# A change to a kernel

A Trainium2 kernel in raw Bass. Each change is traced through the code before it is run; then its result is given, and at the end why.

## The inputs

From the reference program:

~~~python
D_MODEL = 1024
BATCH = 1
SEQ = 512
DEPTH = 2
GRID_W = 64
CTX_LEN = 256
N_MIXERS = 4
RMS_EPS = 1e-6
D_FF = 4 * D_MODEL
GA_HEAD_DIM = 128
GA_N_HEADS = D_MODEL // GA_HEAD_DIM
GA_N_KV = 2
GA_GROUP = GA_N_HEADS // GA_N_KV
ROPE_THETA = 10000.0
Q_BLOCK = 128
HY_ORDER = 2
HY_SHORT = 3
HY_FILTER_HIDDEN = 64
HY_BANDS = 16
HY_EMB = 1 + 2 * HY_BANDS
HY_DECAY_SHORT = 0.3
HY_DECAY_LONG = 1.5
HY_TARGET = 1e-2
SSM_D_INNER = 2 * D_MODEL
SSM_HEAD_DIM = 64
SSM_N_HEADS = SSM_D_INNER // SSM_HEAD_DIM
SSM_GROUPS = 4
SSM_D_STATE = 128
SSM_CONV = 3
SSM_CHUNK = 128
SSM_GN = SSM_GROUPS * SSM_D_STATE
SSM_IN_DIM = 2 * SSM_D_INNER + 2 * SSM_GN + 2 * SSM_N_HEADS
NA_HEAD_DIM = 64
NA_N_HEADS = D_MODEL // NA_HEAD_DIM
NA_KH = 8
NA_KW = 16
kernel_name = 'hybrid_dit_interleaved_prefix_ctx'
~~~

The reference program's inputs, by name, type and shape:

~~~text
x: float32 [1, 512, 1024]
c: float32 [1, 1024]
ctx: float32 [1, 256, 1024]
c_ctx: float32 [1024]
ada_w: float32 [2, 1024, 6144]
ada_b: float32 [2, 6144]
norm_g: float32 [2, 4, 1024]
mlp_w1: float32 [2, 1024, 4096]
mlp_w2: float32 [2, 4096, 1024]
ga_w_in: float32 [1, 1024, 1536]
ga_q_gain: float32 [1, 128]
ga_k_gain: float32 [1, 128]
ga_w_out: float32 [1, 1024, 1024]
hy_w_in: float32 [1, 1024, 3072]
hy_conv_w: float32 [1, 3, 3072]
hy_conv_b: float32 [1, 3072]
hy_f_w1: float32 [1, 33, 64]
hy_f_b1: float32 [1, 64]
hy_f_w2: float32 [1, 64, 64]
hy_f_b2: float32 [1, 64]
hy_f_w3: float32 [1, 64, 4096]
hy_f_freq: float32 [1, 2, 64]
hy_skip: float32 [1, 2, 1024]
hy_w_out: float32 [1, 1024, 1024]
ssm_w_in: float32 [0, 1024, 5184]
ssm_conv_w: float32 [0, 3, 3072]
ssm_conv_b: float32 [0, 3072]
ssm_dt_bias: float32 [0, 2, 32]
ssm_a_log: float32 [0, 2, 32]
ssm_d: float32 [0, 32]
ssm_norm_g: float32 [0, 2048]
ssm_w_out: float32 [0, 2048, 1024]
na_w_in: float32 [0, 1024, 3072]
na_rpb: float32 [0, 16, 15, 31]
na_w_out: float32 [0, 1024, 1024]
~~~

## The kernel

This version passes the check below. Parts that the changes do not touch are left out, as marked.

~~~python
import math
from contextlib import ExitStack
import concourse.bass as bass
import concourse.mybir as mybir
import numpy as np
F32 = mybir.dt.float32
F32R = mybir.dt.float32r
ALU = mybir.AluOpType
ACT = mybir.ActivationFunctionType
AX = mybir.AxisListType
P = 128
D = 1024
KC = D // P
NT = 512
# ... lines 15 to 21 left out
QT = NT // P
# ... lines 23 to 26 left out
QUARTERS = 4
# ... lines 28 to 30 left out
UNIT_K = [QKV_ORDER.index(NH + g) for g in range(NKV)]
UNIT_V = [QKV_ORDER.index(NH + NKV + g) for g in range(NKV)]
OUT_UNITS = 8
MLP_UNITS = QUARTERS * 16
# ... lines 35 to 38 left out
U_HY = U_MLP0 + MLP_UNITS
# ... lines 40 to 44 left out
ADA_RING = 4
ADA_HEAD = 8
ADA_OUT = 24
ADA_ATT = 8
ADA_QUARTER = 16
ADA_ROWS = 80
C_G, C_AB, C_QG, C_KG = 0, 64, 160, 161
C_CW, C_CB, C_SK, C_F = 162, 234, 258, 274
NCOLS = 280
CE, CO, SE, SO, CEI, SEI = range(6)
# ... lines 55 to 58 left out
def build(nc, xT, ctxT, cT, cols, wpack, ahead, apack, fw1, fw2, fw3, featsT, decay, tables, consts, ropes, fdram, out):
    with ExitStack() as ctx:
        def sb(name, shape, dt=F32, stack=ctx):
            return stack.enter_context(nc.sbuf_tensor(name, shape, dt))
        def sem(name):
            return ctx.enter_context(nc.semaphore(name))
# ... lines 65 to 67 left out
        whi = sb("whi", [P, 4, D], F32R)
        wlo = sb("wlo", [P, 4, D], F32R)
        araw = sb("araw", [P, 2, D])
        x = sb("x", [P, KC, NT])
        hhi = sb("hhi", [P, KC, NT], F32R)
        hlo = sb("hlo", [P, KC, NT], F32R)
        ghi = sb("ghi", [P, KC, NT], F32R)
        glo = sb("glo", [P, KC, NT], F32R)
# ... lines 76 to 78 left out
        S = sb("scratch", [P, 12, NT])
        cst = sb("consts", [P, 2, P])
        col = sb("cols", [P, NCOLS])
# ... lines 82 to 89 left out
        asum = sb("asum", [P, ADA_QUARTER])
        qg = sb("qg", [P, 1])
        rq = sb("rq", [P, NH * QT])
        bmax = sb("bmax", [P, 2])
# ... lines 94 to 100 stand in the diff
        y = S[:, 0:KC, :]
        with ExitStack() as area:
            thi = sb("thi", [P, 6, NT], F32R, area)
# ... lines 104 to 123 left out
        with ExitStack() as area:
# ... lines 125 to 128 left out
            es = sb("es", [P, 4, NT], F32, area)
        with ExitStack() as area:
            sb("below2", [P, 12 * NT], F32, area)
            amore = sb("amore", [P, ADA_RING - 2, D], F32, area)
            crow1 = sb("crow1", [P, D], F32, area)
        AB = ctx.enter_context(nc.psum_tensor("bank01", [P, 2, NT], F32))
        B2 = ctx.enter_context(nc.psum_tensor("bank2", [P, NT], F32))
        B3 = ctx.enter_context(nc.psum_tensor("bank3", [P, NT], F32))
        SC = ctx.enter_context(nc.psum_tensor("bank45", [P, 2, NT], F32))
        SD = ctx.enter_context(nc.psum_tensor("bank67", [P, 2, NT], F32))
# ... lines 139 to 151 left out
        arow_in = [sem(f"arow_in{n}") for n in range(ADA_RING)]
# ... lines 153 to 157 left out
        root_done = sem("root_done")
# ... lines 159 to 164 left out
        xrow_done = sem("xrow_done")
        x_out = sem("x_out")
        first_hi = sem("first_hi")
# ... lines 168 to 173 stand in the diff
        relu_done = sem("relu_done")
        hi_done = sem("hi_done")
        lo_done = sem("lo_done")
        unit_done = sem("unit_done")
        evac_done = sem("evac_done")
# ... lines 179 to 181 left out
        ahead_in = [sem(f"ahead_in{n}") for n in range(ADA_RING)]
# ... lines 183 to 194 left out
        thi_done = sem("thi_done")
# ... lines 196 to 217 left out
        scaled_done = sem("scaled_done")
        x_done = sem("x_done")
        ht_done = sem("ht_done")
        hhi_done = sem("hhi_done")
        h_done = sem("h_done")
# ... lines 223 to 248 left out
        g_full = sem("g_full")
        ghi_done = sem("ghi_done")
        g_done = sem("g_done")
        centre_done = sem("centre_done")
        tap_done = sem("tap_done")
# ... lines 254 to 265 left out
        conv_done = sem("conv_done")
# ... lines 267 to 320 left out
        UNIT_RAW = (es[:, 0, :], tap2[:, 0, :])
        UNIT_TAPS = (es[:, 1, :], tap2[:, 1, :])
        SPEC = (S[:, 10, :], es[:, 2, :], S[:, 11, :], S[:, 8, :])
        XC, XC_, XS, XS_ = (S[:, 8 + n, :] for n in range(4))
        def jobs_of(t):
            return [(n, job) for n, job in enumerate(JOBS) if job[0] == t]
        NQ = NH * QT
# ... lines 328 to 338 stand in the diff
            at = 48 * BOUND[b][4] + BOUND[b][5]
            return mods[:, at:at + KC]
        FCOL = {n: C_F + n for n in range(4)}
        def f(ap):
            return ap.bitcast(F32)
# ... lines 344 to 346 left out
        def filter_weights(q, rows, tile=fs):
            at = 4 * (q % 2) + q // 2
# ... lines 349 to 363 left out
        def gcol(l, n, j):
            return gain[:, l, n, j:j + 1]
        def shift(l, t, j, v=0):
            return mods[:, 96 * v + 48 * l + t + j:96 * v + 48 * l + t + j + 1]
# ... lines 368 to 389 left out
        def _(sp):
# ... lines 391 to 446 left out
            def load_row(r, k, used=None, early=False):
                if used is not None:
                    sp.wait_ge(arow_done, used)
                sp.dma_start(arow_slot(k, early), apack[r]).then_inc(arow_in[k], 16)
            for r in range(ADA_ATT):
                load_row(r, r % ADA_RING, r - ADA_RING + 1 if r >= ADA_RING else None, True)
            for r in range(ADA_ATT, ADA_ATT + ADA_RING):
                if r == ADA_ATT + 2:
                    sp.wait_ge(olo_done, NQ // 2)
                load_row(r, r % ADA_RING, r - ADA_RING + 1)
            for j in range(OUT_UNITS):
                u = U_OUT0 + 5 + j
                load_unit(u, u % 2)
# ... lines 460 to 471 stand in the diff
            load_units(U_HY + 5, UNITS)
            for i in range(X_GROUPS):
                sp.wait_ge(x_done, 3 * X_GROUPS + i + 1)
# ... lines 475 to 480 left out
        def _(pool):
# ... lines 482 to 490 left out
            def x_add(i):
# ... lines 492 to 494 left out
                TTP(XSQ[0], XSQ[0], XSQ[i + 1], ALU.add).then_inc(xadd_done, 1)
# ... lines 496 to 568 left out
        def _(act):
            own = Own(act, own_act)
            A = nc.scalar.activation
            def prep(u, s, r):
                act.wait_ge(raw_in[r], (u - r) * 8 + 16)
                if not isinstance(u, int) or u >= 4:
                    act.wait_ge(unit_done, u - 3)
                A(whi[:, s, :], raw[:, r, :], ACT.Copy).then_inc(hi_done, 1)
# ... lines 577 to 688 left out
            for t in range(QKV_UNITS + 2):
# ... lines 690 to 696 left out
                for n, (_, ps, w, r, key, hi, lo) in jobs_of(t - 1):
                    act.wait_ge(job_ss, n + 1)
                    if key:
                        dst = root_of(n)
                    else:
                        h, w = UNIT_Q.index(t - 1), QT
                        dst = rq[:, h * QT:(h + 1) * QT]
# ... lines 704 to 758 left out
            A(crow1[:, :], crow, ACT.Copy).then_inc(crow_done, 1)
# ... lines 760 to 764 left out
            def out_units(u0, b):
# ... lines 766 to 769 left out
                for j in range(OUT_UNITS):
                    u = u0 + j
                    prep(u + AHEAD, (j + AHEAD) % 4, (j + AHEAD) % 2)
                    act.wait_ge(unit_done, u + 1)
                    y_square(b, j, AB[:, j % 2, :])
                    A(y[:, j, :], AB[:, j % 2, :], ACT.Copy, scale=gcol(b // 2, 1, j)).then_inc(evac_done, 1)
                    if b == 0 and j in (1, 3, 5):
                        third = j // 2
                        act.wait_ge(table2_in, 16 * (third + 1))
                        A(t2hi[:, 2 * third:2 * third + 2, :], S[:, 8:10, :], ACT.Copy).then_inc(thi_done, 1)
            def roots(m):
                act.wait_ge(col_done, m + 1)
                A(nroot[:, :], B2[:, 0:QT], ACT.Sqrt, scale=1.0 / D, bias=epst[:, 0:1]).then_inc(root_done, 1)
            def boundary(b):
# ... lines 784 to 796 stand in the diff
                        x_square(i)
                    for j in range(2 * i, 2 * i + 2):
# ... lines 799 to 838 stand in the diff
                    if first and j == 0:
                        act.wait_ge(unit_done, u0 + FIRST)
                    A(ghi[:, j, :], S[:, 10 + j % 2, :], ACT.Copy).then_inc(ghi_done, 1)
# ... lines 842 to 844 left out
                for j in range(8):
# ... lines 846 to 848 left out
                    if last:
                        act.wait_ge(evac_done, u + 1)
                        y_square(2 * l + 1, j, y[:, j, :])
                        act.wait_ge(ysq_done, KC * (2 * l + 1) + j + 1)
                        A(y[:, j, :], y[:, j, :], ACT.Copy, scale=gcol(l, 3, j)).then_inc(yg_done, 1)
            out_units(U_OUT0, 0)
            boundary(0)
            quarter(0, 0, first=True)
            with act.Fori(1, QUARTERS - 1) as q:
# ... lines 858 to 885 stand in the diff
                    A(zhi[:, tt, :], SCD[tt // 2][:, tt % 2, :], ACT.Copy).then_inc(zhi_done, 1)
            def skip(k):
                o, c = STAGES[k]
                for j in range(4 * c, 4 * c + 4):
                    A(y[:, j, :], y[:, j, :], ACT.Copy,
                      scale=col[:, C_SK + 8 * o + j:C_SK + 8 * o + j + 1]).then_inc(skip_done, 1)
            def odd_halves(m):
# ... lines 893 to 895 left out
                A(S[:, 9, :], SC[:, 1, :], ACT.Copy).then_inc(odd_done, 1)
                A(S[:, 10, :], SD[:, 1, :], ACT.Copy).then_inc(odd_done, 1)
            def spectrum_hi(m):
                if m % 2 == 0 and m:
                    act.wait_ge(inv_done, 2 * m)
# ... lines 901 to 914 stand in the diff
                    spectrum_hi(0)
                    hy_prep(6)
                    odd_halves(1)
                else:
                    hy_prep(n - 1)
                    skip(k)
                    hy_prep(n)
                    odd_halves(2 * k)
                    hy_prep(n + 1)
# ... lines 924 to 931 left out
            def z3_his(j):
                A(ghi[:, j, :], y[:, j, :], ACT.Copy).then_inc(z3_hi, 1)
            hy_prep(20)
            act.wait_ge(inv_done, 16)
            for i in range(4):
# ... lines 937 to 939 left out
                act.wait_ge(tap_done, 21 + i)
# ... lines 941 to 952 left out
        def _(dve):
            own = Own(dve, own_dve)
            TT = nc.vector.tensor_tensor
            STT = nc.vector.scalar_tensor_tensor
            TS = nc.vector.tensor_scalar
            def prep(u, s, r):
                dve.wait_ge(hi_done, u + 1)
                TT(wlo[:, s, :], raw[:, r, :], f(whi[:, s, :]), ALU.subtract).then_inc(lo_done, 1)
# ... lines 961 to 978 left out
            def modulation(b):
# ... lines 980 to 989 left out
                def scaled(dst, m, g, v=0):
                    at = 96 * v + 48 * l + 8 * m
                    return STT(dst, mods[:, at:at + 8], 1.0, col[:, C_G + 8 * g:C_G + 8 * g + 8], ALU.add, ALU.mult)
                def gated(m, n):
                    at = 48 * l + 8 * m
# ... lines 995 to 1030 left out
            def weight_sums(q):
                at = 4 * (q % 2) + q // 2
# ... lines 1033 to 1193 left out
            for n in range(NQ + 6):
                m = n - 2
                if 0 <= m < NQ:
# ... lines 1197 to 1200 left out
                    TS(PROB[m % 2], PROB[m % 2], rinv[:, m % 2:m % 2 + 1], None, ALU.mult).then_inc(p_done, 1)
                m = n - 3
                if 0 <= m < NQ:
                    dve.wait_ge(phi_done, m + 1)
                    at = slice((m % 2) * P, (m % 2 + 1) * P)
                    TT(plo[:, m // 2 % 2, :, at], turned(m).rearrange("p (b c) -> p b c", b=KT),
                       f(phi[:, m // 2 % 2, :, at]), ALU.subtract).then_inc(plo_done, 1)
# ... lines 1208 to 1215 left out
                if n < NQ and n % 4 == 3:
# ... lines 1217 to 1219 left out
                    ada_row(r % ADA_RING, r // ADA_RING + 1, mods[:, 16 + r:17 + r], True)
            def inverse(m):
                dve.wait_ge(root_done, m + 1)
                nc.vector.reciprocal(nroot[:, :], nroot[:, :]).then_inc(inverse_done, 1)
            def boundary(b):
                lo_, no_, ls, ts = BOUND[b][2:]
                if b < 3:
# ... lines 1227 to 1232 stand in the diff
                    dve.wait_ge(evac_done, (U_OUT0, U_OUT1)[b // 2] + KC)
                dve.wait_ge(row_done, b + 1)
# ... lines 1235 to 1258 stand in the diff
                    return
# ... lines 1260 to 1305 stand in the diff
                rows = 0 if l else ADA_QUARTER if not last else ADA_ROWS - ADA_OUT - (QUARTERS - 1) * ADA_QUARTER
                def modulate(s):
# ... lines 1308 to 1317 stand in the diff
                for j in range(8):
                    u = u0 + 8 + j
                    if not last or u + AHEAD < UNITS:
                        prep(u + AHEAD, (j + AHEAD) % 4, (j + AHEAD) % 2)
                    dve.wait_ge(unit_done, u + 1)
                    if first:
                        nc.vector.tensor_copy(y[:, j, :], AB[:, j % 2, :]).then_inc(evac_done, 1)
                    else:
                        if j == 0:
                            dve.wait_ge(evac_done, u0)
                        TT(y[:, j, :], y[:, j, :], AB[:, j % 2, :], ALU.add).then_inc(evac_done, 1)
                    modulate(8 + j)
                if rows:
                    dve.wait_ge(arow_done, ADA_OUT + ADA_QUARTER * q + rows)
                    at = 40 + ADA_QUARTER * q
                    TT(mods[:, bass.ds(at, rows)], asum[:, 0:rows],
                       col[:, bass.ds(C_AB + at, rows)], ALU.add).then_inc(bias_done, 1)
                    dve.wait_ge(bias_done, q + 1)
            modulation(1)
            dve.wait_ge(lo_done, U_OUT0 + AHEAD)
            dve.wait_ge(crow_done, 3)
            for j in range(OUT_UNITS):
# ... lines 1340 to 1342 left out
                if j in (1, 3, 5):
                    third = j // 2
                    at = slice(2 * third, 2 * third + 2)
                    dve.wait_ge(thi_done, 2 + third)
                    TT(t2lo[:, at, :], S[:, 8:10, :], f(t2hi[:, at, :]), ALU.subtract).then_inc(tlo_done, 1)
            modulation(2)
            boundary(0)
            quarter(0, 0, first=True)
            modulation(3)
            with dve.Fori(1, QUARTERS - 1) as q:
                quarter(0, q)
# ... lines 1354 to 1371 stand in the diff
            def hy_unit(n):
                taps(n)
                if n >= KC:
                    gate(n)
            def spectrum_sums(m):
# ... lines 1377 to 1379 left out
                c = own.mark(TT(XC, SC[:, 0, :], XC_, ALU.add))
# ... lines 1381 to 1403 left out
            def spectrum_ends(m):
                e2, e3 = es[:, 2, :], es[:, 3, :]
                TT(SPEC[0], e2, e3, ALU.add).then_inc(spec_full, 1)
                TT(SPEC[2], XC, XC_, ALU.add).then_inc(spec_full, 1)
# ... lines 1408 to 1411 left out
                for i, e in enumerate((0, 2, 1, 3)):
                    dve.wait_ge(spec_hi, 4 * m + i + 1)
                    TT(glo[:, 2 * e + m % 2, :], SPEC[e], f(ghi[:, 2 * e + m % 2, :]),
                       ALU.subtract).then_inc(spec_lo, 1)
# ... lines 1416 to 1427 stand in the diff
                    TT(zlo[:, tt, :], SCD[tt // 2][:, tt % 2, :], f(zhi[:, tt, :]), ALU.subtract).then_inc(zlo_done, 1)
            def conv(k, i):
                j = 4 * STAGES[k][1] + i
                dve.wait_ge(inv_done, 4 * k + i + 1)
                dve.wait_ge(skip_done, 4 * k + i + 1)
                v = y[:, j, :].rearrange("p (m two) -> p two m", two=2)
                STT(v, (B2, B3)[i % 2][:, :].rearrange("p (two m) -> p two m", two=2), 1.0 / 512, v,
                    ALU.mult, ALU.add).then_inc(conv_done, 1)
# ... lines 1436 to 1445 stand in the diff
            hy_unit(6)
            spectrum_ends(0)
            hy_prep(6)
            spectrum_sums(1)
            hy_unit(7)
# ... lines 1451 to 1504 left out
        def _(pe):
            mm = nc.tensor.matmul
            def mm3(o, lh, ll, rh, rl, first, last):
                mm(o, lh, rh, start=first, stop=False)
                mm(o, lh, rl, start=False, stop=False)
                return mm(o, ll, rh, start=False, stop=last)
            def unit_ready(u, evacs=None):
                pe.wait_ge(hi_done, u + 1)
                pe.wait_ge(lo_done, u + 1)
                if evacs is not None:
                    pe.wait_ge(evac_done, evacs)
                elif not isinstance(u, int) or u >= 2:
                    pe.wait_ge(evac_done, u - 1)
            def unit(u, s, o, hi, lo, chunk_ready=None, evacs=None):
                unit_ready(u, evacs)
                for k in range(KC):
                    if chunk_ready:
                        chunk_ready(k)
                    w = slice(k * P, (k + 1) * P)
                    ins = mm3(o, whi[:, s, w], wlo[:, s, w], hi[:, k, :], lo[:, k, :], k == 0, k == KC - 1)
                return ins
# ... lines 1526 to 1568 left out
            def filter_dft(m):
# ... lines 1570 to 1574 left out
                for n, pair in enumerate(((CE, CO), (SE, SO))):
# ... lines 1576 to 1583 left out
                    for i, kind in enumerate(pair):
                        at = 4 * n + 2 * i
# ... lines 1586 to 1615 left out
            for t in range(QKV_UNITS + 2):
# ... lines 1617 to 1624 left out
                elif t < QKV_UNITS:
                    first = t == UNIT_K[0]
# ... lines 1627 to 1667 left out
            for n in range(NQ + 5):
# ... lines 1669 to 1689 left out
                if n == 1:
                    pe.wait_ge(cdiag_done, KC)
                    mm(B2[:, :], ones, S[:, 4, :], start=True, stop=True)
                    mm(B3[:, :], ones, S[:, 5, :], start=True, stop=True).then_inc(csum_done, 1)
                if n >= 5:
                    prob_values((n - 5) // 2, (n - 5) % 2)
            def square_column(o, src, first, last):
                if first:
                    mm(o, ones[0:FH, :], ident[0:FH, P - QT:P], start=True, stop=False)
                for c in range(QT):
                    ins = mm(o[:, c:c + 1], src[:, c * P:(c + 1) * P], ones[:, 0:1], start=False,
                             stop=last and c == QT - 1)
                return ins
            def root_rows(m):
                pe.wait_ge(inverse_done, m + 1)
                for c in range(QT):
                    ins = mm(B3[:, c * P:(c + 1) * P], nroot[:, c:c + 1].to_broadcast([P, P]), ident, start=True,
                             stop=True)
                ins.then_inc(row_done, 1)
# ... lines 1709 to 1742 stand in the diff
                pe.wait_ge(xacc_done, XADDS * (b + 1))
                square_column(XCOLS, S[:, 11, :], False, True).then_inc(xcol_done, 1)
            def x_rows(b):
                pe.wait_ge(xinverse_done, b + 1)
                for c in range(QT):
                    ins = mm(XROWS[:, c * P:(c + 1) * P], xroot[:, c:c + 1].to_broadcast([P, P]), ident, start=True,
                             stop=True)
                ins.then_inc(xrow_done, 1)
            def first_units(b):
                u0 = NEXT_UNIT[b]
# ... lines 1753 to 1770 stand in the diff
                products(1, (5, 6))
                x_rows(b)
# ... lines 1773 to 1783 stand in the diff
                        unit(u0 + 4 * i + s, s, AB[:, s % 2, :], hi, lo,
                             ready if s == 0 else None).then_inc(unit_done, 1)
            def quarter(l, q, first=False):
                u0 = (U_MLP0, U_MLP1)[l] + 16 * q
# ... lines 1788 to 1796 stand in the diff
            pe.wait_ge(plo_done, NQ)
            out_units(U_OUT0, hhi, hlo, lambda k: pe.wait_ge(olo_done, NQ // 2))
            boundary(0)
            quarter(0, 0, first=True)
            with pe.Fori(1, QUARTERS) as q:
                quarter(0, q)
            boundary(1)
# ... lines 1804 to 1817 stand in the diff
                        at = tt // 2 + 256 * (tt % 2)
                        ins = nc.tensor.transpose(SCD[tt // 2][:, tt % 2, i * P:(i + 1) * P],
                                                  y[:, 4 * STAGES[k][1] + i, at:at + 255:2], ident)
                        if i == 3:
                            ins.then_inc(zt_done, 1)
            def forward(k, ft):
# ... lines 1824 to 1828 left out
                for kind, bank in ((CE, SC[:, 0, :]), (CO, SC[:, 1, :]), (SE, SD[:, 0, :]), (SO, SD[:, 1, :])):
                    at = 2 if kind in (CO, SO) else 0
# ... lines 1831 to 1835 left out
            def inverse(k, i):
                if i == 0:
                    pe.wait_ge(spec_lo, 8 * k + 8)
                if 4 * k + i >= 2:
                    pe.wait_ge(conv_done, 4 * k + i - 1)
                bank = (B2, B3)[i % 2]
# ... lines 1842 to 1957 left out
~~~

## The check

Each version is built for the chip and then run in the instruction-level simulator with its race detector on. The run must end, and the outputs must be finite and agree with the reference within bounds. A version can fail by a data race, a semaphore race, a deadlock, NaN or inf, wrong values, a read of memory that it has not written, or a refusal by the build. The simulator fills memory that was never written with NaN and refuses most reads of bytes that still belong to an earlier tile. The race detector takes semaphore waits and drains, with what follows from them, as order. Queue order serves between TensorE's matmuls and transposes, except in the row-tile case below; on another engine it does not order a compute instruction's write after an earlier compute instruction's read, whatever the distance. It also counts as data races, when nothing orders them, two engines on one PSUM bank and 32-partition quadrant, reads included; two matmuls from different row tiles of one tiling mode into one bank and quadrant; and two Pool instructions in which different Q7 cores both read or both write the same 16 partitions, the cores being counted from each operand's start partition. A wait on an engine's compute instruction covers its earlier compute instructions. Most reads of SBUF or PSUM bytes last written under another tensor's name are refused, padding included.

## Change 1, to the kernel above

~~~diff
--- before.py
+++ after.py
@@ -94,7 +94,7 @@
         nroot = sb("nroot", [P, QT])
         xroot = sb("xroot", [P, QT])
         shs = sb("shs", [P, KC, 2], F32R)
-        shc = sb("shc", [P, 4])
+        shc = sb("shc", [P, 6])
         epst = sb("eps", [P, 1])
         tap2 = sb("tap2", [P, 2, NT])
         ident, ones = (cst[:, n, :] for n in range(2))
@@ -168,6 +168,8 @@
         first_lo = sem("first_lo")
         shift_hi = sem("shift_hi")
         shift_lo = sem("shift_lo")
+        shiftrow_done = sem("shiftrow_done")
+        shiftline_done = sem("shiftline_done")
         shiftcol_done = sem("shiftcol_done")
         shift_done = sem("shift_done")
         xspread_done = sem("xspread_done")
@@ -328,11 +330,21 @@
         STAGES = [(0, 0), (0, 1), (1, 0), (1, 1)]
         BOUND = [(0, 1, 0, 2, 0, 24), (0, 3, 1, 0, 1, 0), (1, 1, 1, 2, 1, 24), (1, 3, None, None, None, None)]
         NEXT_UNIT = (U_MLP0, U_HY, U_MLP1)
-        FIRST = 4
-        FIRST_BANKS = (AB[:, 0, :], AB[:, 1, :], SC[:, 0, :], B2[:, :], B3[:, :])
+        FIRST, CHUNKED = 6, 4
+        FIRST_BANKS = (AB[:, 0, :], AB[:, 1, :], SC[:, 0, :], B2[:, :], B3[:, :], AB[:, 1, :])
+        SHIFT_SETS = ((0, CHUNKED), (CHUNKED, FIRST))
         X_GROUPS = 4
         XADDS = KC - 2
-        XCOLS, XROWS, XSPREAD, SHIFTS = SD[:, 0, 0:QT], SD[:, 1, :], es[:, 3, :], SC[:, 1, 0:2 * 4]
+        XCOLS, XROWS, XSPREAD = SD[:, 0, 0:QT], SD[:, 1, :], es[:, 3, :]
+        SHIFT_ROW, SHIFT_LINE = SC[0:2, 1, :], es[0:2, 2, :]
+        SHIFT_COLS = SC[:, 1, 0:2 * CHUNKED]
+        NORMED = amore[:, :, :].rearrange("p a (b n) -> p (a b) n", b=2)
+        def normed(b, j):
+            return NORMED[:, j % 4, :] if b == 1 else y[:, j, :]
+        def first_value(b, i):
+            if b == 1:
+                return UNIT_RAW[i % 2]
+            return S[:, 8 + i, :] if i < 2 else y[:, i, :]
         def operand_base(b):
             return 2 * KC + KC * b
         def shifts(b):
@@ -460,12 +472,12 @@
                 for r in range(2 * j + ADA_ATT + ADA_RING, 2 * j + ADA_ATT + ADA_RING + 2):
                     load_row(r, r % ADA_RING, r - ADA_RING + 1)
             def load_quarter(q, rows):
-                for s in range(17):
+                for s in range(18):
                     if s < 16:
                         load_unit(U_MLP0 + 5 + 16 * q + s, (s + 1) % 2)
-                    if 1 <= s <= rows:
-                        r = ADA_OUT + ADA_QUARTER * q + s - 1
-                        load_row(r + ADA_RING, (s - 1) % ADA_RING, r + 1)
+                    if 2 <= s <= rows + 1:
+                        r = ADA_OUT + ADA_QUARTER * q + s - 2
+                        load_row(r + ADA_RING, (s - 2) % ADA_RING, r + 1)
             with sp.Fori(0, QUARTERS - 1) as q:
                 load_quarter(q, ADA_QUARTER)
             load_quarter(QUARTERS - 1, ADA_ROWS - ADA_RING - ADA_OUT - (QUARTERS - 1) * ADA_QUARTER)
@@ -784,13 +796,24 @@
                 if b < 3:
                     act.wait_ge(mod_done, (3, 5, 5)[b])
                     A(shs[:, :, 0], shifts(b), ACT.Copy).then_inc(shift_hi, 1)
+                u0 = NEXT_UNIT[b]
+                if b < 3:
+                    prep(u0 + 3, 3, 1)
                 roots(b)
                 if b == 3:
                     return
-                u0 = NEXT_UNIT[b]
-                prep(u0 + 3, 3, 1)
                 def x_square(i):
                     A(y[:, 2 * i:2 * i + 2, :], x[:, 2 * i:2 * i + 2, :], ACT.Square).then_inc(xsquare_done, 1)
+                def shift_line(n):
+                    act.wait_ge(shiftrow_done, 2 * b + n + 1)
+                    i0, i1 = SHIFT_SETS[n]
+                    at = slice(0, (i1 - i0) * P)
+                    A(SHIFT_LINE[:, at], SHIFT_ROW[:, at], ACT.Copy).then_inc(shiftline_done, 1)
+                def normed_his(js):
+                    for j in js:
+                        act.wait_ge(ht_done, operand_base(b) + j + 1)
+                        A(hhi[:, j, :], normed(b, j), ACT.Identity,
+                          bias=shift(BOUND[b][4], BOUND[b][5], j)).then_inc(hhi_done, 1)
                 for i in range(X_GROUPS):
                     act.wait_ge(x_done, X_GROUPS * b + i + 1)
                     if i == 3:
@@ -799,40 +822,60 @@
                         A(ghi[:, j, :], x[:, j, :], ACT.Copy, scale=gcol(*BOUND[b][2:4], j)).then_inc(first_hi, 1)
                     if i < 3:
                         x_square(i)
+                    if i == 0:
+                        shift_line(0)
                 act.wait_ge(xcol_done, b + 1)
                 A(xroot[:, :], XCOLS, ACT.Sqrt, scale=1.0 / D, bias=epst[:, 0:1]).then_inc(xroot_done, 1)
                 prep(u0 + 4, 0, 0)
                 act.wait_ge(xrow_done, b + 1)
                 A(XSPREAD, XROWS, ACT.Copy).then_inc(xspread_done, 1)
-                for j in range(KC):
-                    act.wait_ge(ht_done, operand_base(b) + j + 1)
-                    A(hhi[:, j, :], y[:, j, :], ACT.Identity,
-                      bias=shift(BOUND[b][4], BOUND[b][5], j)).then_inc(hhi_done, 1)
-                    if j == 2:
-                        prep(u0 + 5, 1, 1)
-                    if j == 5:
-                        prep(u0 + 6, 2, 0)
+                if b == 1:
+                    hy_first(0)
+                    hy_first(1)
+                    prep(u0 + 5, 1, 1)
+                    hy_first(2)
+                    hy_first(3)
+                    normed_his(range(4))
+                    prep(u0 + 6, 2, 0)
+                    normed_his(range(4, KC))
+                    shift_line(1)
+                    return
+                normed_his(range(2))
+                prep(u0 + 5, 1, 1)
+                normed_his(range(2, 6))
+                prep(u0 + 6, 2, 0)
+                normed_his(range(6, KC))
+                shift_line(1)
+                prep(u0 + 7, 3, 1)
+            def hy_centre(n):
+                centre = y[:, n, :] if n < KC else UNIT_TAPS[n % 2]
+                A(centre, UNIT_RAW[n % 2], ACT.Identity, scale=col[:, C_CW + 24 + n:C_CW + 25 + n],
+                  bias=col[:, C_CB + n:C_CB + n + 1]).then_inc(centre_done, 1)
+            def hy_first(n):
+                act.wait_ge(evac_done, U_HY + n + 1)
+                act.wait_ge(shift_done, 2 + n // CHUNKED + 1)
+                own(A(UNIT_RAW[n % 2], UNIT_RAW[n % 2], ACT.Identity, bias=shc[:, n:n + 1]))
+                hy_centre(n)
             def quarter(l, q, first=False, last=False):
                 u0 = (U_MLP0, U_MLP1)[l] + 16 * q
                 c0 = l * 32 + 8 * q
                 for j in range(8):
-                    if not first or j >= 4:
+                    if not first or j >= 5:
                         prep(u0 + j + AHEAD, (j + AHEAD) % 4, (j + AHEAD) % 2)
                     if j >= 2:
                         act.wait_ge(g_done, c0 + j - 1)
                     elif not first:
                         act.wait_ge(evac_done, u0)
                         act.wait_ge(g_done, c0)
-                    relu = S[:, 8 + j % 2, :]
+                    relu = first_value(2 * l, j) if first and j < FIRST else S[:, 8 + j % 2, :]
                     if first and j < FIRST:
                         act.wait_ge(evac_done, u0 + j + 1)
-                        act.wait_ge(shift_done, 4 * l + (2 if j == 3 else 1))
+                        act.wait_ge(shift_done, 4 * l + j // CHUNKED + 1)
                         A(relu, relu, ACT.Relu, bias=shc[:, j:j + 1]).then_inc(relu_done, 1)
                         act.wait_ge(relu_done, FIRST * l + j + 1)
                     else:
                         act.wait_ge(unit_done, u0 + j + 1)
-                        bank = FIRST_BANKS[j] if first and j == FIRST else AB[:, j % 2, :]
-                        A(relu, bank, ACT.Relu).then_inc(evac_done, 1)
+                        A(relu, AB[:, j % 2, :], ACT.Relu).then_inc(evac_done, 1)
                         act.wait_ge(evac_done, u0 + j + 1)
                     A(S[:, 10 + j % 2, :], relu, ACT.Square).then_inc(g_full, 1)
                     act.wait_ge(g_full, c0 + j + 1)
@@ -858,28 +901,17 @@
                 quarter(0, q)
             quarter(0, QUARTERS - 1, last=True)
             boundary(1)
-            def hy_centre(n):
-                centre = y[:, n, :] if n < KC else UNIT_TAPS[n % 2]
-                A(centre, UNIT_RAW[n % 2], ACT.Identity, scale=col[:, C_CW + 24 + n:C_CW + 25 + n],
-                  bias=col[:, C_CB + n:C_CB + n + 1]).then_inc(centre_done, 1)
             def hy_unit(n):
                 u = U_HY + n
                 act.wait_ge(unit_done, u + 1)
                 if n >= 2:
                     act.wait_ge(tap_done, n - 1)
-                bank = FIRST_BANKS[n] if n == FIRST else AB[:, n % 2, :]
-                A(UNIT_RAW[n % 2], bank, ACT.Copy).then_inc(evac_done, 1)
+                A(UNIT_RAW[n % 2], AB[:, n % 2, :], ACT.Copy).then_inc(evac_done, 1)
                 act.wait_ge(evac_done, u + 1)
                 hy_centre(n)
             def hy_prep(n):
                 u = U_HY + n + AHEAD
                 prep(u, u % 4, u % 2)
-            act.wait_ge(h_done, operand_base(1) + KC)
-            for n in range(FIRST):
-                act.wait_ge(evac_done, U_HY + n + 1)
-                act.wait_ge(shift_done, 2 + (2 if n == 3 else 1))
-                own(A(UNIT_RAW[n % 2], UNIT_RAW[n % 2], ACT.Identity, bias=shc[:, n:n + 1]))
-                hy_centre(n)
             def z_hi(k):
                 for tt in range(4):
                     act.wait_ge(zt_done, 4 * k + tt + 1)
@@ -901,14 +933,15 @@
                 for i, e in enumerate((0, 2, 1, 3)):
                     act.wait_ge(spec_full, 4 * m + i + 1)
                     A(ghi[:, 2 * e + m % 2, :], SPEC[e], ACT.Copy).then_inc(spec_hi, 1)
-            hy_prep(4)
-            hy_unit(4)
+            act.wait_ge(h_done, operand_base(1) + KC)
             for k in range(4):
                 z_hi(k)
                 n = 4 * (k + 1)
                 if k == 0:
+                    hy_prep(4)
+                    hy_first(4)
+                    hy_first(5)
                     skip(0)
-                    hy_unit(5)
                     hy_prep(5)
                     odd_halves(0)
                     hy_unit(6)
@@ -1227,6 +1260,8 @@
                     dve.wait_ge(shift_hi, b + 1)
                     TT(shs[:, :, 1], shifts(b), f(shs[:, :, 0]), ALU.subtract).then_inc(shift_lo, 1)
                 inverse(b)
+                if b < 3:
+                    prep(NEXT_UNIT[b] + 3, 3, 1)
                 if b % 2:
                     dve.wait_ge(yg_done, KC * (b // 2 + 1))
                 else:
@@ -1235,24 +1270,38 @@
                 def group(i):
                     js = slice(2 * i, 2 * i + 2)
                     rows = B3[:, :].unsqueeze(1).broadcast_to([P, 2, NT])
-                    TT(y[:, js, :], y[:, js, :], rows, ALU.mult).then_inc(scaled_done, 1)
+                    if i:
+                        dve.wait_ge(x_done, X_GROUPS * b + i)
+                    TT(SD[:, :, :], y[:, js, :], rows, ALU.mult).then_inc(scaled_done, 1)
                     dve.wait_ge(scaled_done, X_GROUPS * b + i + 1)
-                    TT(x[:, js, :], x[:, js, :], y[:, js, :], ALU.add).then_inc(x_done, 1)
+                    TT(x[:, js, :], x[:, js, :], SD[:, :, :], ALU.add).then_inc(x_done, 1)
                 def first_part(j):
                     dve.wait_ge(first_hi, KC * b + j + 1)
                     dve.wait_ge(x_done, X_GROUPS * b + j // 2 + 1)
                     STT(glo[:, j, :], x[:, j, :], gcol(lo_, no_, j), f(ghi[:, j, :]), ALU.mult,
                         ALU.subtract).then_inc(first_lo, 1)
-                def shift_sums(i0, i1):
-                    dve.wait_ge(shiftcol_done, 2 * b + i1 - 2)
-                    nc.vector.tensor_reduce(out=shc[:, i0:i1], in_=SHIFTS[:, 2 * i0:2 * i1].rearrange("p (a b) -> p a b", b=2),
+                def shift_sums(n):
+                    dve.wait_ge(shiftcol_done, 2 * b + n + 1)
+                    i0, i1 = SHIFT_SETS[n]
+                    nc.vector.tensor_reduce(out=shc[:, i0:i1],
+                                            in_=SHIFT_COLS[:, 0:2 * (i1 - i0)].rearrange("p (a b) -> p a b", b=2),
                                             op=ALU.add, axis=AX.X).then_inc(shift_done, 1)
-                def scaled_part(j):
-                    STT(y[:, j, :], x[:, j, :], gcol(lo_, no_, j), XSPREAD, ALU.mult, ALU.mult).then_inc(ht_done, 1)
+                def normed_part(j):
+                    if b == 1 and j >= 4:
+                        dve.wait_ge(h_done, operand_base(b) + j - 3)
+                    STT(normed(b, j), x[:, j, :], gcol(lo_, no_, j), XSPREAD, ALU.mult, ALU.mult).then_inc(ht_done, 1)
                 def low_part(j):
                     dve.wait_ge(hhi_done, operand_base(b) + j + 1)
-                    STT(hlo[:, j, :], y[:, j, :], shift(ls, ts, j), f(hhi[:, j, :]), ALU.add,
+                    STT(hlo[:, j, :], normed(b, j), shift(ls, ts, j), f(hhi[:, j, :]), ALU.add,
                         ALU.subtract).then_inc(h_done, 1)
+                def normed_parts(extras):
+                    for j in range(KC + 1):
+                        if j < KC:
+                            normed_part(j)
+                        if j:
+                            low_part(j - 1)
+                        if j in extras:
+                            extras[j]()
                 if b == 3:
                     for i in range(X_GROUPS):
                         group(i)
@@ -1260,46 +1309,59 @@
                 u0 = NEXT_UNIT[b]
                 group(0)
                 first_part(0)
-                prep(u0 + 3, 3, 1)
                 first_part(1)
                 group(1)
                 first_part(2)
                 group(2)
                 first_part(3)
                 group(3)
-                shift_sums(0, 3)
+                shift_sums(0)
                 for j in range(4, KC):
                     first_part(j)
                 dve.wait_ge(xroot_done, b + 1)
                 nc.vector.reciprocal(xroot[:, :], xroot[:, :]).then_inc(xinverse_done, 1)
                 prep(u0 + 4, 0, 0)
                 dve.wait_ge(xspread_done, b + 1)
-                for j in range(KC + 1):
-                    if j < KC:
-                        scaled_part(j)
-                    if j:
-                        low_part(j - 1)
-                    if j == 3:
-                        first_evac(b, 0)
-                    if j == 4:
-                        prep(u0 + 5, 1, 1)
-                    if j == 5:
-                        first_evac(b, 1)
-                    if j == 7:
-                        prep(u0 + 6, 2, 0)
-                shift_sums(3, 4)
+                if b == 1:
+                    first_evac(1, 0)
+                    first_evac(1, 1)
+                    taps(0)
+                    first_evac(1, 2)
+                    taps(1)
+                    prep(u0 + 5, 1, 1)
+                    first_evac(1, 3)
+                    taps(2)
+                    taps(3)
+                    normed_parts({4: lambda: prep(u0 + 6, 2, 0)})
+                    shift_sums(1)
+                    first_evac(1, 4)
+                    first_evac(1, 5)
+                    return
+                normed_parts({2: lambda: prep(u0 + 5, 1, 1), 4: lambda: first_evac(b, 0),
+                              5: lambda: first_evac(b, 1), 6: lambda: prep(u0 + 6, 2, 0)})
+                prep(u0 + 7, 3, 1)
+                for i in range(2, 5):
+                    first_evac(b, i)
+                shift_sums(1)
+                first_evac(b, 5)
             def first_evac(b, i):
                 dve.wait_ge(unit_done, NEXT_UNIT[b] + i + 1)
                 dve.wait_ge(xspread_done, b + 1)
-                if b == 1:
-                    if i >= 2:
-                        dve.wait_ge(tap_done, i - 1)
-                    dst = UNIT_RAW[i % 2]
+                if b == 1 and i >= 2:
+                    dve.wait_ge(tap_done, i - 1)
+                TT(first_value(b, i), FIRST_BANKS[i], XSPREAD, ALU.mult).then_inc(evac_done, 1)
+            def taps(n):
+                dve.wait_ge(centre_done, n + 1)
+                raw_unit = UNIT_RAW[n % 2]
+                dst = y[:, n, :] if n < KC else UNIT_TAPS[n % 2]
+                own(STT(dst[:, 1:NT], raw_unit[:, 0:NT - 1], col[:, C_CW + n:C_CW + n + 1], dst[:, 1:NT],
+                        ALU.mult, ALU.add))
+                ins = STT(dst[:, 0:NT - 1], raw_unit[:, 1:NT], col[:, C_CW + 48 + n:C_CW + 49 + n], dst[:, 0:NT - 1],
+                          ALU.mult, ALU.add)
+                if n < KC:
+                    ins.then_inc(tap_done, 1)
                 else:
-                    if i >= 2:
-                        dve.wait_ge(g_full, 16 * b + i - 1)
-                    dst = S[:, 8 + i % 2, :]
-                TT(dst, FIRST_BANKS[i], XSPREAD, ALU.mult).then_inc(evac_done, 1)
+                    own(ins)
             def quarter(l, q, first=False, last=False):
                 u0 = (U_MLP0, U_MLP1)[l] + 16 * q
                 c0 = l * 32 + 8 * q
@@ -1308,10 +1370,8 @@
                     if s < rows:
                         ada_row(s % ADA_RING, 7 + 4 * q + s // ADA_RING, asum[:, s:s + 1])
                 for j in range(8):
-                    if not first or j >= 4:
+                    if not first or j >= 5:
                         prep(u0 + j + AHEAD, (j + AHEAD) % 4, (j + AHEAD) % 2)
-                    if first and j < 2:
-                        first_evac(2 * l, j + 2)
                     dve.wait_ge(ghi_done, c0 + j + 1)
                     TT(glo[:, j, :], S[:, 10 + j % 2, :], f(ghi[:, j, :]), ALU.subtract).then_inc(g_done, 1)
                     modulate(j)
@@ -1354,18 +1414,6 @@
             quarter(0, QUARTERS - 1, last=True)
             modulation(4)
             boundary(1)
-            def taps(n):
-                dve.wait_ge(centre_done, n + 1)
-                raw_unit = UNIT_RAW[n % 2]
-                dst = y[:, n, :] if n < KC else UNIT_TAPS[n % 2]
-                own(STT(dst[:, 1:NT], raw_unit[:, 0:NT - 1], col[:, C_CW + n:C_CW + n + 1], dst[:, 1:NT],
-                        ALU.mult, ALU.add))
-                ins = STT(dst[:, 0:NT - 1], raw_unit[:, 1:NT], col[:, C_CW + 48 + n:C_CW + 49 + n], dst[:, 0:NT - 1],
-                          ALU.mult, ALU.add)
-                if n < KC:
-                    ins.then_inc(tap_done, 1)
-                else:
-                    own(ins)
             def gate(n):
                 dve.wait_ge(conv_done, n - 7)
                 TT(y[:, n % KC, :], y[:, n % KC, :], UNIT_TAPS[n % 2], ALU.mult).then_inc(tap_done, 1)
@@ -1416,12 +1464,6 @@
             def hy_prep(n):
                 u = U_HY + n + AHEAD
                 prep(u, u % 4, u % 2)
-            taps(0)
-            first_evac(1, 2)
-            taps(1)
-            first_evac(1, 3)
-            taps(2)
-            taps(3)
             def z_los(k):
                 for tt in range(4):
                     dve.wait_ge(zhi_done, 4 * k + tt + 1)
@@ -1436,10 +1478,10 @@
             def z3_los(j):
                 dve.wait_ge(z3_hi, 2 * (j % 4) + j // 4 + 1)
                 TT(glo[:, j, :], y[:, j, :], f(ghi[:, j, :]), ALU.subtract).then_inc(z3_lo, 1)
+            z_los(0)
             hy_prep(4)
-            hy_unit(4)
-            z_los(0)
-            hy_unit(5)
+            taps(4)
+            taps(5)
             hy_prep(5)
             spectrum_sums(0)
             spectrum_products(0)
@@ -1709,34 +1751,39 @@
             def keep_busy(n):
                 for i in range(n):
                     mm(SC[:, 0, :], t2hi[:, 0, 0:P], t2hi[:, 1 + i % 5, :], start=True, stop=True)
-            def shift_column(b, i, ks):
-                for k in ks:
+            def shift_rows(b, n):
+                i0, i1 = SHIFT_SETS[n]
+                s0, w0 = i0 % 4, i1 - i0
+                for k in range(KC):
                     w = slice(k * P, (k + 1) * P)
-                    mm(SHIFTS[:, 2 * i:2 * i + 2], whi[:, i, w], shs[:, k, :], start=k == 0, stop=False)
-                    ins = mm(SHIFTS[:, 2 * i:2 * i + 2], wlo[:, i, w], shs[:, k, :], start=False, stop=k == KC - 1)
-                return ins
+                    for part in (whi, wlo):
+                        ins = mm(SHIFT_ROW[:, 0:w0 * P], shs[:, k, :], part[:, s0:s0 + w0, w],
+                                 start=k == 0 and part is whi, stop=k == KC - 1 and part is wlo)
+                ins.then_inc(shiftrow_done, 1)
+            def shift_columns(b, n):
+                i0, i1 = SHIFT_SETS[n]
+                pe.wait_ge(shiftline_done, 2 * b + n + 1)
+                for i in range(i1 - i0):
+                    ins = nc.tensor.transpose(SHIFT_COLS[:, 2 * i:2 * i + 2], SHIFT_LINE[:, i * P:(i + 1) * P],
+                                              cst[0:2, 0, 0:2])
+                ins.then_inc(shiftcol_done, 1)
             def boundary(b):
-                if b < 3:
-                    pe.wait_ge(shift_lo, b + 1)
-                    pe.wait_ge(hi_done, NEXT_UNIT[b] + 3)
-                    pe.wait_ge(lo_done, NEXT_UNIT[b] + 3)
-                    if b == 2:
-                        pe.wait_ge(conv_done, 16)
-                    shift_column(b, 0, range(0, 4))
-                else:
-                    keep_busy(3)
+                if b == 0:
+                    pe.wait_ge(thi_done, 4)
+                keep_busy(3)
                 pe.wait_ge(yacc_done, (KC - 2) * (b + 1))
+                if b == 2:
+                    pe.wait_ge(conv_done, 16)
                 square_column(B2[:, 0:QT], S[:, 11, :], True, False)
                 pe.wait_ge(ysq_done, KC * (b + 1))
                 square_column(B2[:, 0:QT], S[:, 10, :], False, True).then_inc(col_done, 1)
-                if b < 3:
-                    shift_column(b, 0, range(4, KC))
-                else:
-                    keep_busy(3)
+                keep_busy(3)
                 root_rows(b)
                 if b < 3:
-                    shift_column(b, 1, range(KC))
-                    shift_column(b, 2, range(KC)).then_inc(shiftcol_done, 1)
+                    pe.wait_ge(shift_lo, b + 1)
+                    pe.wait_ge(hi_done, NEXT_UNIT[b] + CHUNKED)
+                    pe.wait_ge(lo_done, NEXT_UNIT[b] + CHUNKED)
+                    shift_rows(b, 0)
             def x_columns(b):
                 pe.wait_ge(xsquare_done, X_GROUPS * (b + 1))
                 square_column(XCOLS, y[:, KC - 1, :], True, False)
@@ -1753,18 +1800,17 @@
                 def products(i, ks):
                     for k in ks:
                         w = slice(k * P, (k + 1) * P)
-                        ins = mm3(FIRST_BANKS[i], whi[:, i, w], wlo[:, i, w], ghi[:, k, :], glo[:, k, :], k == 0,
+                        ins = mm3(FIRST_BANKS[i], whi[:, i % 4, w], wlo[:, i % 4, w], ghi[:, k, :], glo[:, k, :], k == 0,
                                   k == KC - 1)
                     return ins
                 pe.wait_ge(evac_done, u0)
+                pe.wait_ge(root_done, b + 1)
                 for k in range(5):
                     pe.wait_ge(first_lo, KC * b + k + 1)
-                    for i in range(FIRST):
-                        if k == 0 and i == 3:
-                            pe.wait_ge(hi_done, u0 + FIRST)
-                            pe.wait_ge(lo_done, u0 + FIRST)
-                            pe.wait_ge(root_done, b + 1)
+                    for i in range(CHUNKED):
                         products(i, (k,))
+                    if k == 0:
+                        shift_columns(b, 0)
                 pe.wait_ge(first_lo, KC * (b + 1))
                 products(0, (5, 6, 7)).then_inc(unit_done, 1)
                 x_columns(b)
@@ -1773,11 +1819,15 @@
                 products(1, (7,)).then_inc(unit_done, 1)
                 products(2, (5, 6, 7)).then_inc(unit_done, 1)
                 products(3, (5, 6, 7)).then_inc(unit_done, 1)
+                pe.wait_ge(scaled_done, X_GROUPS * (b + 1))
+                unit_ready(u0 + 4, u0)
+                products(4, range(KC)).then_inc(unit_done, 1)
+                unit_ready(u0 + 5, u0 + 2)
                 pe.wait_ge(shift_done, 2 * b + 1)
-                shift_column(b, 3, range(KC)).then_inc(shiftcol_done, 1)
-                pe.wait_ge(scaled_done, X_GROUPS * (b + 1))
-                unit(u0 + FIRST, 0, FIRST_BANKS[FIRST], hhi, hlo,
-                     lambda k: pe.wait_ge(h_done, operand_base(b) + k + 1), u0).then_inc(unit_done, 1)
+                shift_rows(b, 1)
+                products(5, range(0, 4))
+                shift_columns(b, 1)
+                products(5, range(4, KC)).then_inc(unit_done, 1)
             def out_units(u0, hi, lo, ready):
                 with pe.Fori(0, OUT_UNITS // 4) as i:
                     for s in range(4):
@@ -1788,9 +1838,11 @@
                 c0 = l * 32 + 8 * q
                 if first:
                     first_units(2 * l)
-                for j in range(FIRST + 1 if first else 0, 8):
+                for j in range(FIRST if first else 0, 8):
+                    normed = first and j == FIRST
                     unit(u0 + j, j % 4, AB[:, j % 2, :], hhi, hlo,
-                         evacs=u0 + 2 if first and j < 7 else None).then_inc(unit_done, 1)
+                         (lambda k: pe.wait_ge(h_done, operand_base(2 * l) + k + 1)) if normed else None,
+                         u0 + 2 if normed else None).then_inc(unit_done, 1)
                 for j in range(8):
                     unit(u0 + 8 + j, j % 4, AB[:, j % 2, :], ghi, glo,
                          (lambda k: pe.wait_ge(g_done, c0 + k + 1)) if j == 0 else None).then_inc(unit_done, 1)
@@ -1804,14 +1856,14 @@
             def hy_unit(n):
                 u = U_HY + n
                 unit(u, u % 4, AB[:, n % 2, :], hhi, hlo,
-                     evacs=U_HY + 2 if n in (5, 6) else None).then_inc(unit_done, 1)
+                     (lambda k: pe.wait_ge(h_done, operand_base(1) + k + 1)) if n == FIRST else None,
+                     U_HY + 2 if n == FIRST else None).then_inc(unit_done, 1)
             first_units(1)
-            hy_unit(5)
             def transposes(k):
                 if k:
                     pe.wait_ge(spec_free, 2 * k)
                 else:
-                    pe.wait_ge(evac_done, U_HY + FIRST)
+                    pe.wait_ge(evac_done, U_HY + CHUNKED)
                 for i in range(4):
                     pe.wait_ge(tap_done, 4 * k + i + 1)
                     for tt in range(4):
~~~

### Trace

1. Hunks in order.
- `shc` grows to `[P, 6]`; new semaphores `shiftrow_done` and `shiftline_done`.
- `FIRST` 4→6, `CHUNKED = 4`. `FIRST_BANKS` has six entries. `SHIFT_ROW` (partitions 0-1) and `SHIFT_COLS` both lie in `SC[:, 1]`; `SHIFT_LINE` is `es[0:2, 2]`; `NORMED` views `amore`.
- SP: ada row loads move one step later.
- ACT: `prep(u0+3)` precedes `roots`; adds `shift_line`, `normed_his`, `hy_first`; `prep(u0+7)` joins boundaries 0 and 2; quarter indices change.
- DVE: `group` stages through `SD`; `shift_sums` takes a set; `normed_parts` is new; `first_evac`, `taps` and `shift_sums(1)` are reordered.
- PE: `shift_rows`, `shift_columns`, `keep_busy` in every boundary, units 4 and 5 as `products`; `hy_unit(5)` removed; `transposes(0)` waits `U_HY + CHUNKED`.

2. SP: can the row loads now block the unit loads? Boundary 0 preps units 3 to 7. Unit 7 loads at s=2, after lo of unit 5, and before that step's row, which waits `arow_done` 25 from `modulate(0)`. Unit 8 (s=3) needs lo of 6; unit 9 needs lo of 7; unit 10 needs lo of 8, prepped at j=5. `modulate(7)` needs row 31, loaded at s=5 after unit 10, while prep 8 happened at DVE j=5. The last trip, s=17, waits for `modulate(15)`, and the next quarter's j=2 wants s=0's unit. No cycle.

3. DVE `group`: `TT(SD, y, rows)` has one PSUM input, `TT(x, x, SD)` has one, and the outputs are fp32: legal. Overwriting `SD` for i=1..3 follows `dve.wait_ge(x_done, X_GROUPS * b + i)`. PE writes `XCOLS` after `xsquare_done` 4(b+1), which follows each `x_done`. At b≥1, ACT's earlier read of `XROWS` is covered by the previous `xspread_done` wait.

4. Set 0: `shift_rows(b, 0)` gives 4×128 = 512 columns into one bank from slots 0-3, after hi and lo reach `u0+4`. ACT copies the row after `shiftrow_done` 2b+1; PE transposes after `shiftline_done` 2b+1; `SHIFT_COLS` uses 8 columns. The transpose input has two partitions, its identity is `cst[0:2, 0, 0:2]`, and the output is `[128, 2]` fp32. `shift_sums(0)` waits `shiftcol_done` 2b+1. The second `shift_rows` overwrites the bank only after `pe.wait_ge(shift_done, 2 * b + 1)`. Set 0 closes.

5. Can slot 0 be rewritten while `shift_rows(b, 1)` reads it? Prep of `u0+8` waits only `unit_done` `u0+5`, which is posted before those reads. ACT has already waited `shiftrow_done` 2b+2 in `shift_line(1)`, and DVE's prep follows that ACT instruction through `hi_done`. Safe.

6. Boundary 0: `first_evac(b, 2..5)` writes `y[:, i]`, which `low_part(i)` read on the same DVE queue. `low_part(7)` waits for the last `hhi_done`, whose ACT instruction waited for `normed_part(7)`. That was issued after `low_part(5)`. Reads of y[2] to y[5] are therefore complete, and ACT's too.

7. Quarter counters. `relu_done` has six per layer, matching `FIRST * l + j + 1`. `shift_done` needed is 1,2 for layer 0 and 5,6 for layer 1. For `evac_done`, ACT's j=6 increment comes after its wait for `u0+6` at j=5, so no increments mix. PE unit 6 into AB0 needs `u0+1` and waits `u0+2`; unit 7 into AB1 waits `u0+6`. `ghi` is overwritten after `unit_done` `u0+6`. These agree.

8. Boundary 1 liveness. DVE: evac 0,1, taps 0, evac 2, taps 1, prep 5, evac 3, taps 2,3, `normed_parts`, `shift_sums(1)`, evac 4,5. ACT: `hy_first` 0,1, prep 5, `hy_first` 2,3, his 0-3, prep 6, his 4-7, `shift_line(1)`. DVE's prep 6 at j=4 comes after low 3, whose hi precedes ACT's prep 6. `NORMED` slot j%4 is reused after `h_done` base+j-3. The previous `amore` readers ended at the DVE wait for `arow_done` 80. No cycle appears.

9. What protects bank `SC[:, 1]` after boundary 1? `shift_columns(1, 1)` leaves four columns there, read by DVE's `shift_sums(1)`, which posts `shift_done` 4. PE then issues the rest of `products(5, ...)`. `transposes(0)` writes `SCD[tt // 2][:, tt % 2, ...]`; tt=1 is `SC[:, 1, i*P:(i+1)*P]`, and i=0 covers the `SHIFT_COLS` columns.

10. Its waits are `pe.wait_ge(evac_done, U_HY + CHUNKED)` and `pe.wait_ge(tap_done, 4 * k + i + 1)`, so U_HY+4 and taps 1 to 4. Evacuation 4 is `first_evac(1, 3)`; tap 4 is `taps(3)`. Both stand on DVE before `normed_parts` and `shift_sums(1)`. Neither covers a later DVE read. In the old order `first_evac(1, 3)` followed `shift_sums(3, 4)`, so the U_HY+4 wait covered it; the move removes that cover.

11. Could another PE wait cover it? Inside `first_units(1)` the waits include `shift_done` 3, `evac_done` U_HY+2, and `shiftline_done` 4, the last of which is ACT's. The calls after `transposes` are left out. If `hy_unit(6)` were issued first, it would wait h_done up to base+8 (`low_part(7)`, still ahead of `shift_sums(1)`) and evacuation U_HY+2. Unit 7 cannot come first: its weights come from ACT's `hy_prep(4)`, issued after `z_hi(0)`, which needs these transposes. ACT's `z_hi(0)` lies downstream too. No printed line orders the read.

12. The order PE needs is a DVE read before a PE write in the same bank and all quadrants. The Trainium skill's PSUM page says TensorE and VectorE touching one bank and quadrant together is a collision that the hardware does not arbitrate; engines are ordered only by semaphores. This pair has none.

13. Remaining places: `keep_busy` reads `t2hi` after `thi_done` 4, all three thirds, and `SC[:, 0]` is refilled in PE order. B3 for unit 4 follows `scaled_done`; B2 for unit 3 follows `root_done`. Bytes aliased by `es[0:2, 2]` before boundary 0 lie in left-out declarations.

14. The forecast is a data race: PE's first `transposes(0)` write into `SC[:, 1]` against DVE's `shift_sums(1)` read in boundary 1. It is unordered on every schedule; no deadlock or build refusal was found ahead of it. The remaining doubt is a wait hidden in the left-out PE calls.

Verdict before the run: it fails with a data race (chance of passing: 9 in 100).

### Result

The version was refused by the build.

~~~text
IndexError: tuple index out of range
  line 2006, in kernel: build(nc, *args)
  line 580, in build: @block.scalar
  line 984, in _: boundary(3)
  line 799, in boundary: u0 = NEXT_UNIT[b]
~~~

## Trying a fix

The message says that the ACT body's call `boundary(3)` reached `u0 = NEXT_UNIT[b]` and indexed past the tuple. `NEXT_UNIT` holds `(U_MLP0, U_HY, U_MLP1)`, indices 0 to 2. The change moved the lookup above `roots(b)` and the `b == 3` return so that `prep(u0 + 3, 3, 1)` could come early. It guarded the `prep`, but not the lookup. The repair must put the lookup under `b < 3`; DVE and PE already guard theirs. The refusal also hid the race of trace steps 9 to 12: `transposes(0)` overwrites `SC[:, 1]`, while DVE's `shift_sums(1)` now follows evacuation `U_HY + CHUNKED`. PE needs `shift_done` 4, posted by that read itself, so a wait there is the narrowest cover.

~~~diff
--- before.py
+++ after.py
@@ -797,6 +797,6 @@
                     act.wait_ge(mod_done, (3, 5, 5)[b])
                     A(shs[:, :, 0], shifts(b), ACT.Copy).then_inc(shift_hi, 1)
-                u0 = NEXT_UNIT[b]
                 if b < 3:
+                    u0 = NEXT_UNIT[b]
                     prep(u0 + 3, 3, 1)
                 roots(b)
@@ -1865,4 +1865,5 @@
                 else:
                     pe.wait_ge(evac_done, U_HY + CHUNKED)
+                    pe.wait_ge(shift_done, 4)
                 for i in range(4):
                     pe.wait_ge(tap_done, 4 * k + i + 1)
~~~

Boundary 3 now runs `roots(3)` and returns without a lookup. `shift_done` rises twice per boundary, so 4 is boundary 1's second sum. It depends on `shiftcol_done` 4, which PE posts before `transposes(0)`, and on ACT's `shift_line(1)`, which precedes `z_hi(0)`; no cycle arises. The remaining risk is a fault that the refusal hid: the shape of the matmuls in `shift_rows`, or aliasing in left-out declarations. Chance of passing: 72 in 100.

The patched version passed the check.

The run confirms that the build ends and the check passes with both hunks; it tests neither alone, so the race is not proven, and nothing was run on a chip. The guard cures the refusal. The wait holds `transposes(0)` behind `shift_sums(1)`. Within `normed_parts` that can affect only the end: PE already waits for `shiftline_done` 4, which ACT posts after its last `normed_his`, so only `low_part(6)` and `low_part(7)` could still be outstanding. Waiting for `U_HY + FIRST` would also cover the read, but later. "`shift_done` rises twice per boundary" holds for boundaries 0 to 2; boundary 3 returns before both sums.

## Why change 1 failed

The rule is plain Python indexing, applied while Python builds the ACT stream: an index is evaluated where it stands, whatever guard follows it. The printed tuple settles it. Before the change, `if b == 3: return` stood above the lookup and protected it.

On a chip. The build refuses this version, so no program exists and nothing reaches a chip.

The trace in hindsight. Step 1 recorded "`prep(u0+3)` precedes `roots`" but not that `u0 = NEXT_UNIT[b]` moved above the return, and no later step ran ACT's `boundary` with b = 3. Step 14's "no deadlock or build refusal was found" therefore left out one of the four values, and its forecast of a data race was not the result: the build refused the version. The four-entry `BOUND` and the surviving `if b == 3:` return below the lookup pointed to it.

Steps 9 to 12 named a second fault, the unordered `shift_sums(1)` read. The build stopped first, so no run showed the race. The patched version adds `pe.wait_ge(shift_done, 4)` before the transposes, which supplies the missing order. That fits the reading, but no result confirms that the wait was needed, and the PE calls after `transposes` is defined are left out, so a wait among them cannot be excluded.

Step 10's remark that the old evacuation wait covered the earlier `shift_sums(3, 4)` agrees with the removed lines.

To carry over. When a change moves a table lookup above an early return, evaluate the lookup for every value with which the function is called, the one that used to return included; a guard around the later use does not protect the lookup.
